# A change to a kernel

A Trainium2 kernel in raw Bass. Each change is traced through the code before it is run; then its result is given, and at the end why.

## The inputs

From the reference program:

~~~python
D_MODEL = 1024
BATCH = 1
SEQ = 1024
DEPTH = 1
GRID_W = 64
CTX_LEN = 256
HEAD_DIM = 64
DIFF_HEADS = 4
DIFF_V_DIM = 2 * HEAD_DIM
GQA_HEADS = 8
GQA_KV_HEADS = 2
MIX_WIDTH = DIFF_HEADS * DIFF_V_DIM + GQA_HEADS * HEAD_DIM
IN_SIZES = (DIFF_HEADS * 2 * HEAD_DIM, DIFF_HEADS * 2 * HEAD_DIM, DIFF_HEADS * DIFF_V_DIM,
            GQA_HEADS * HEAD_DIM, GQA_KV_HEADS * HEAD_DIM, GQA_KV_HEADS * HEAD_DIM)
IN_WIDTH = sum(IN_SIZES)
ROPE_THETA = 10000.0
Q_BLOCK = 128
N_EXPERTS = 64
N_GROUPS = 8
TOPK_GROUPS = 4
TOP_K = 8
EXPERT_DIM = 256
SHARED_DIM = 256
ROUTED_SCALE = 2.5
EXPERT_BLOCK = 256
N_MOD = 6
EPS = 1e-6
kernel_name = "hybrid_diffattn_gqa_moe_dit_block"
_drawn_inputs = setup_inputs
def setup_inputs(seed: int = 0) -> dict:
    key = jax.random.key(seed)
    ks = jax.random.split(key, 32)
    f32 = jnp.float32
    def nrm(k, shape, scale):
        return jax.random.normal(k, shape, f32) * scale
    def gain(k, shape):
        return 1.0 + 0.1 * jax.random.normal(k, shape, f32)
    L, D = DEPTH, D_MODEL
    return {
        "x": nrm(ks[0], (BATCH, SEQ, D), 1.0),
        "c": nrm(ks[1], (BATCH, D), 1.0),
        "ctx": nrm(ks[2], (BATCH, CTX_LEN, D), 1.0),
        "c_ctx": nrm(ks[3], (D,), 1.0),
        "w_mod": nrm(ks[4], (L, D, N_MOD * D), D ** -0.5),
        "b_mod": nrm(ks[5], (L, N_MOD * D), 0.02),
        "g_pre_mix": gain(ks[6], (L, D)),
        "g_post_mix": gain(ks[7], (L, D)),
        "w_in": nrm(ks[8], (L, D, IN_WIDTH), D ** -0.5),
        "q_norm_g": gain(ks[9], (L, HEAD_DIM)),
        "k_norm_g": gain(ks[10], (L, HEAD_DIM)),
        "lambda_q1": nrm(ks[11], (L, HEAD_DIM), 0.1),
        "lambda_k1": nrm(ks[12], (L, HEAD_DIM), 0.1),
        "lambda_q2": nrm(ks[13], (L, HEAD_DIM), 0.1),
        "lambda_k2": nrm(ks[14], (L, HEAD_DIM), 0.1),
        "subln_g": gain(ks[15], (L, DIFF_V_DIM)),
        "w_out": nrm(ks[16], (L, MIX_WIDTH, D), MIX_WIDTH ** -0.5),
        "g_pre_ffn": gain(ks[17], (L, D)),
        "g_post_ffn": gain(ks[18], (L, D)),
        "w_router": nrm(ks[19], (L, D, N_EXPERTS), D ** -0.5),
        "router_bias": nrm(ks[20], (L, N_EXPERTS), 0.01),
        "w_exp_gate": nrm(ks[21], (L, N_EXPERTS, D, EXPERT_DIM), D ** -0.5),
        "w_exp_up": nrm(ks[22], (L, N_EXPERTS, D, EXPERT_DIM), D ** -0.5),
        "w_exp_down": nrm(ks[23], (L, N_EXPERTS, EXPERT_DIM, D), EXPERT_DIM ** -0.5),
        "w_sh_gate": nrm(ks[24], (L, D, SHARED_DIM), D ** -0.5),
        "w_sh_up": nrm(ks[25], (L, D, SHARED_DIM), D ** -0.5),
        "w_sh_down": nrm(ks[26], (L, SHARED_DIM, D), SHARED_DIM ** -0.5),
    }
def setup_inputs(seed=0):
    import zlib
    import numpy as np
    out = dict(_drawn_inputs(seed))
    spreads = {}
    factors = {}
    for name, (base, spread) in spreads.items():
        noise = np.random.default_rng([zlib.crc32(name.encode()), seed]).standard_normal(out[name].shape)
        drawn = base * np.exp(spread * noise) if base else spread * noise
        out[name] = __import__('jax').numpy.asarray(drawn.astype(out[name].dtype))
    for name, factor in factors.items():
        out[name] = (out[name] * factor).astype(out[name].dtype)
    return out
~~~

## The kernel

This version passes the check below. Parts that the changes do not touch are left out, as marked.

~~~python
import math
from contextlib import ExitStack
import numpy as np
import concourse.bass as bass
from concourse import mybir
F32 = mybir.dt.float32
BF16 = mybir.dt.bfloat16
I32 = mybir.dt.int32
U32 = mybir.dt.uint32
ALU = mybir.AluOpType
ACT = mybir.ActivationFunctionType
AX = mybir.AxisListType
P = 128
D = 1024
KD = D // P
SEQ, CTX = 1024, 256
NT, NC = SEQ // P, CTX // P
KT_N = NT + NC
KEYS = SEQ + CTX
HD = 64
DH, GH, GKV = 4, 8, 2
NP = 8
NH = 2 * NP
QKW = 1664
NHEADS = QKW // HD
# ... lines 26 to 34 left out
DIFF_V = 2 * HD
# ... lines 36 to 38 left out
SCALE = HD ** -0.5
# ... lines 40 to 48 left out
def chain(eng, s, start=0):
    n = [0]
    def step(ins):
        n[0] += 1
        ins.then_inc(s, 1)
        eng.wait_ge(s, start + n[0])
    step.n = n
    return step
A1, B1, A1C, B1C, A2, B2, G1, G2 = range(8)
def modulation(b, a, ident, rows, nlam, mhalf, w_in, s_win):
    nc = b.nc
    SL, SW = 2, 512
    NS = 6 * D // SW
    with ExitStack() as ph:
# ... lines 63 to 70 left out
        lamv = b.sb(ph, "lambda_vecs", [P, 4, HD])
        lamj = b.sb(ph, "lambda_prod", [P, 2, HD])
# ... lines 73 to 93 left out
        def _(sp):
# ... lines 95 to 99 left out
            with sp.Fori(1, NS // SL) as i:
                for u in range(SL):
                    sp.wait_ge(s_prod, i * SL + (u - SL + 1))
                    sp.dma_start(ring[:, u], wm[:, :, ds(i * (SL * SW) + u * SW, SW)]).then_inc(s_slab[u], 16)
            sp.dma_start(w_in[:], a["w_in"][0].rearrange("(k p) n -> p k n", p=P)).then_inc(s_win, 16)
        @block.scalar
        def _(act):
            act.dma_start(ident[:], a["k_ident"]).then_inc(s_small, 16)
            act.dma_start(sel[:], a["k_select"]).then_inc(s_small, 16)
            act.dma_start(brow[:], a["b_mod"].broadcast_to([2, 6 * D])).then_inc(s_small, 16)
            for j, g in enumerate(("g_pre_mix", "g_post_mix", "g_pre_ffn", "g_post_ffn")):
                act.dma_start(grow[:, j], a[g].broadcast_to([2, D])).then_inc(s_small, 16)
            for j, v in enumerate(("lambda_q1", "lambda_k1", "lambda_q2", "lambda_k2")):
                act.dma_start(lamv[:, j], a[v].broadcast_to([P, HD])).then_inc(s_small, 16)
# ... lines 114 to 117 left out
            for n in range(1, 16, 2):
                act.wait_ge(s_bc, n + 1)
                r, h = divmod(n, 2)
                act.activation(rows[:, r, h * 512:(h + 1) * 512], ps[:, n % 8], ACT.Copy).then_inc(s_out, 1)
        @block.vector
        def _(dve):
# ... lines 124 to 128 left out
            nc.vector.tensor_tensor(silu[:].rearrange("p k c -> p c k"), sg[:], cs[:], ALU.mult).then_inc(s_silu, 1)
            dve.wait_ge(s_small, NSMALL * 16)
            step(nc.vector.tensor_tensor(lamj[:, 0], lamv[:, 0], lamv[:, 1], ALU.mult))
            step(nc.vector.tensor_tensor(lamj[:, 1], lamv[:, 2], lamv[:, 3], ALU.mult))
            nc.vector.tensor_reduce(lamt[:, 0:2], lamj[:], AX.X, ALU.add).then_inc(s_lam, 1)
# ... lines 134 to 137 left out
            with dve.Fori(0, NS // SL) as i:
                for u in range(SL):
                    dve.wait_ge(s_prod, i * SL + u + 1)
                    at = i * (SL * SW) + u * SW
                    nc.vector.tensor_tensor(mflat[:, ds(at, SW)], ps[0:2, u], brow[:, ds(at, SW)], ALU.add).then_inc(s_row, 1)
            dve.wait_ge(s_row, NS)
            nc.vector.scalar_tensor_tensor(mrow[:, 1], mrow[:, 1], 1.0, grow[:, 0], ALU.add, ALU.mult)
            nc.vector.scalar_tensor_tensor(mrow[:, 4], mrow[:, 4], 1.0, grow[:, 2], ALU.add, ALU.mult)
            nc.vector.tensor_tensor(mrow[:, 2], mrow[:, 2], grow[:, 1], ALU.mult)
            nc.vector.tensor_tensor(mrow[:, 5], mrow[:, 5], grow[:, 3], ALU.mult).then_inc(s_rows, 1)
# ... lines 148 to 152 left out
        def _(pe):
            pe.wait_ge(s_silu, 1)
            with pe.Fori(0, NS // SL) as i:
# ... lines 156 to 161 left out
                    for k in range(KD):
                        last = nc.tensor.matmul(ps[0:2, u], silu[:, k], ring[:, u, k], start=(k == 0), stop=(k == KD - 1))
                    last.then_inc(s_prod, 1)
            pe.wait_ge(s_rows, 1)
            srcs = [(1, 0), (0, 0), (1, 1), (0, 1), (4, 0), (3, 0), (2, 0), (5, 0)]
            for n in range(16):
                r, h = divmod(n, 2)
                src, who = srcs[r]
                if n >= 8:
                    pe.wait_ge(s_out, 8)
                nc.tensor.matmul(ps[:, n % 8], sel[:, who], mrow[:, src, h * 512:(h + 1) * 512],
                                 start=True, stop=True).then_inc(s_bc, 1)
def projections(b, a, ident, rows, mhalf, w_in, s_win, kT, vv, qT_d):
    nc = b.nc
    TURNS = KT_N // 2
    with ExitStack() as ph:
        xt = [b.sb(ph, f"x_tile{u}", [P, D]) for u in range(2)]
        hT = [b.sb(ph, f"hT{u}", [P, KD, P]) for u in range(2)]
        qk = b.sb(ph, "qk_rows", [P, QKW])
        t1 = b.sb(ph, "rope_a", [P, QKW])
        t2 = b.sb(ph, "rope_b", [P, QKW])
        rt = [b.sb(ph, f"rope_table{u}", [P, 2, HD]) for u in range(2)]
        junk = b.sb(ph, "square_out", [P, D], BF16)
        ssq = b.sb(ph, "sum_squares", [P, 2, 2])
        hss = b.sb(ph, "head_squares", [P, 32])
        gq = b.sb(ph, "q_gain", [P, HD])
        gk = b.sb(ph, "k_gain", [P, HD])
        qTs = b.sb(ph, "qT_stage", [P, NP, P])
        psT = b.pb(ph, "ps_transpose", [P, 3, 512])
        psC = b.pb(ph, "ps_chunk", [P, 5, 512])
        s_x = [b.sem(ph, f"x_loaded{u}") for u in range(2)]
        s_rt = [b.sem(ph, f"rope_loaded{u}") for u in range(2)]
        s_gain = b.sem(ph, "gain_loaded")
        s_sq = b.sem(ph, "sum_square")
        s_h = b.sem(ph, "h_ready")
        s_T = b.sem(ph, "group_transposed")
        s_Te = b.sem(ph, "group_out")
        s_ch = b.sem(ph, "chunk_done")
        s_che = b.sem(ph, "chunk_out")
        s_rh = b.sem(ph, "h_rstd")
        s_hv = b.sem(ph, "head_mean_square")
        s_rr = b.sem(ph, "head_rstd")
        s_pool = b.sem(ph, "p_pool")
        s_rope = b.sem(ph, "rope_done")
        s_qd = b.sem(ph, "qT_stored")
        s_dve = b.sem(ph, "p_dve")
        block = ph.enter_context(nc.Block())
# ... lines 209 to 216 stand in the diff
        @block.sync
        def _(sp):
            sp.dma_start(gq[:], a["q_norm_g"].broadcast_to([P, HD])).then_inc(s_gain, 16)
            sp.dma_start(gk[:], a["k_norm_g"].broadcast_to([P, HD])).then_inc(s_gain, 16)
# ... lines 221 to 241 stand in the diff
            def square(i, u):
                act.wait_ge(s_x[u], i * 16 + 16)
                if not (isinstance(i, int) and i + u == 0):
                    act.wait_ge(s_sq, i * 2 + u)
                act.activation(junk[:], xt[u][:], ACT.Square, scale=D ** -0.5, accum_out=ssq[:, u, 0:1]).then_inc(s_sq, 1)
            def out_h(i, u):
                for g in range(2):
                    act.wait_ge(s_T, i * NGR + (HG[u] + g + 1))
# ... lines 250 to 255 stand in the diff
                if c == 1 and u == 0 and not (isinstance(i, int) and i == 0):
                    act.wait_ge(s_rope, i * 2)
                for o, w, kind, at in CH[c][2]:
                    src = psC[:, c, o:o + w]
                    if kind == "gq":
                        src = src.rearrange("p (a j d) -> p a j d", a=2, d=HD)
                        dst = qk[:, at:at + w].rearrange("p (j a d) -> p a j d", a=2, d=HD)
                    elif kind == "qk":
                        dst = qk[:, at:at + w]
                    else:
# ... lines 266 to 303 stand in the diff
                pool.wait_ge(s_sq, i * 2 + (u + 1))
                nc.gpsimd.tensor_tensor(ssq[:, u, 1:2], ssq[:, u, 0:1], mhalf[:, 16:17], ALU.add).then_inc(s_pool, 1)
                pool.wait_ge(s_pool, own)
                nc.gpsimd.tensor_tensor(ssq[:, u, 1:2], ssq[:, u, 1:2], mhalf[:, 0:1], ALU.pow).then_inc(s_rh, 1)
            def rstd_heads(i, u, own):
                pool.wait_ge(s_hv, i * 2 + (u + 1))
                nc.gpsimd.tensor_tensor(hss[:, 16:26], hss[:, 0:10], mhalf[:, 16:26], ALU.add).then_inc(s_pool, 1)
                pool.wait_ge(s_pool, own)
                nc.gpsimd.tensor_tensor(hss[:, 16:26], hss[:, 16:26], mhalf[:, 0:10], ALU.pow).then_inc(s_rr, 1)
            def turn(i, last):
                rstd_heads(i, 0, i * 4 + 3)
                if not last:
                    rstd_h(i + 1, 0, i * 4 + 4)
                    rstd_h(i + 1, 1, i * 4 + 5)
                rstd_heads(i, 1, i * 4 + (4 if last else 6))
            rstd_h(0, 0, 1)
            rstd_h(0, 1, 2)
            with pool.Fori(0, TURNS - 1) as i:
                turn(i, False)
# ... lines 323 to 329 stand in the diff
                ra, rb = (A1C, B1C) if isinstance(i, int) and i == 0 else (A1, B1)
                step(nc.vector.scalar_tensor_tensor(xt[u][:], xt[u][:], sc, rows[:, ra], ALU.mult, ALU.mult))
# ... lines 332 to 340 stand in the diff
                    step(nc.vector.scalar_tensor_tensor(J, X, 1.0 / HD, X, ALU.mult, ALU.mult))
                    ins = nc.vector.tensor_reduce(hss[:, hs:hs + nh], J, AX.X, ALU.add)
                ins.then_inc(s_hv, 1)
                dve.wait_ge(s_rr, i * 2 + (u + 1))
                for at, nh, gain, hs in normed:
                    X = qk[:, at:at + nh * HD].rearrange("p (h d) -> p h d", d=HD)
                    r = hss[:, 16 + hs:16 + hs + nh]
# ... lines 348 to 365 stand in the diff
                if not last:
# ... lines 367 to 381 stand in the diff
                if isinstance(i, int) and i * NGR + n < 3:
                    return
                pe.wait_ge(s_Te, i * NGR + (n - 2))
            def t_h(i, u):
                pe.wait_ge(s_h, i * 2 + (u + 1))
                for g in range(2):
                    bank_free(i, HG[u] + g)
                    for k in range(4):
                        c = (4 * g + k) * P
                        last = nc.tensor.transpose(psT[:, (HG[u] + g) % 3, k * P:(k + 1) * P], xt[u][:, c:c + P], ident[:])
# ... lines 392 to 397 stand in the diff
                        pe.wait_ge(s_che, i * 10 + (5 * (u - 1) + c + 1))
                    for k in range(KD):
                        last = nc.tensor.matmul(psC[:, c, 0:w], hT[u][:, k], w_in[:, k, src:src + w],
                                                start=(k == 0), stop=(k == KD - 1))
                    last.then_inc(s_ch, 1)
# ... lines 403 to 423 stand in the diff
    with ExitStack() as ph:
        qT = b.sb(ph, "qT", [P, NP, P])
        pr = b.sb(ph, "probs", [P, 2, KEYS])
        pT = b.sb(ph, "probsT", [P, 2, KT_N, P])
        mx = b.sb(ph, "chunk_max", [P, 4, 4])
        nb = b.sb(ph, "neg_max", [P, 4])
        sm = b.sb(ph, "chunk_sum", [P, 4, 4])
        rs = b.sb(ph, "row_scale", [P, 8])
        o1 = b.sb(ph, "o_first", [P, DIFF_V])
        o2 = b.sb(ph, "o_diff", [P, DIFF_V])
        oj = b.sb(ph, "o_square", [P, DIFF_V])
        ob = b.sb(ph, "o_tile", [P, D])
        sg = b.sb(ph, "sub_gain", [P, DIFF_V])
        psS = b.pb(ph, "ps_scores", [P, 3, 512])
        psP = b.pb(ph, "ps_probsT", [P, 3, 512])
        psO = b.pb(ph, "ps_out", [P, 2, 512])
        s_q = [b.sem(ph, f"qT_loaded{h}") for h in range(2)]
        s_g = b.sem(ph, "sub_gain_loaded")
        s_qk = b.sem(ph, "scores_chunk")
        s_nb = b.sem(ph, "neg_max_ready")
        s_exp = b.sem(ph, "probs_chunk")
        s_tp = b.sem(ph, "probsT_chunk")
        s_pta = b.sem(ph, "probsT_by_act")
        s_ptd = b.sem(ph, "probsT_by_dve")
        s_pv = b.sem(ph, "pv_done")
        s_of = b.sem(ph, "o_bank_read")
        s_ov = b.sem(ph, "o_mean_square")
        s_or = b.sem(ph, "o_rstd")
        s_ob = b.sem(ph, "o_part")
        s_od = b.sem(ph, "o_stored")
        s_obfree = b.sem(ph, "o_tile_free")
        s_carry = b.sem(ph, "a_carry")
        s_dve = b.sem(ph, "a_dve")
        block = ph.enter_context(nc.Block())
        C3 = 3 * NH
        def half(tile, h):
            return qT_d[ds(tile, 1)].rearrange("o p n -> (o p) n")[:, h * 512:(h + 1) * 512]
        @block.sync
        def _(sp):
            sp.dma_start(sg[:], a["subln_g"].broadcast_to([P, DIFF_V])).then_inc(s_g, 16)
            for h in range(2):
                sp.dma_start(qT[:, 4 * h:4 * h + 4].rearrange("p j n -> p (j n)"), half(NC, h)).then_inc(s_q[h], 16)
            with sp.Fori(0, NT - 1) as i:
                for h in range(2):
                    sp.wait_ge(s_qk, i * C3 + (h + 1) * (C3 // 2))
                    sp.dma_start(qT[:, 4 * h:4 * h + 4].rearrange("p j n -> p (j n)"), half(i + (NC + 1), h)).then_inc(s_q[h], 16)
        @block.gpsimd
        def _(pool):
            pool.sem_inc(s_obfree, 1)
            with pool.Fori(0, NT) as i:
# ... lines 474 to 478 left out
                pool.sem_inc(s_carry, 1)
                pool.dma_start(o_d[ds(i * P, P), :], ob[:]).then_inc(s_od, 16)
                pool.wait_ge(s_od, i * 16 + 16)
                pool.sem_inc(s_obfree, 1)
        @block.scalar
        def _(act):
            act.sem_inc(s_exp, 3)
            with act.Fori(0, NT) as i:
# ... lines 487 to 492 left out
                for k in range(NH):
                    for j in (0, 2):
                        o, w = CW[j]
                        act.wait_ge(s_tp, i * C3 + (3 * k + j + 1))
                        act.activation(pT[:, k % 2, o // P:(o + w) // P], psP[:, j, 0:w].rearrange("p (t n) -> p t n", n=P),
                                       ACT.Copy).then_inc(s_pta, 1)
# ... lines 499 to 501 left out
        def _(dve):
            dve.sem_inc(s_of, 2)
            dve.wait_ge(s_g, 16)
            first = chain(dve, s_dve)
            first(nc.vector.tensor_scalar_mul(sg[:], sg[:], 1.0 - LAM_INIT))
            STEPS = NH * 3 + DH * (2 + 3) + GH * 2
            with dve.Fori(0, NT) as i:
                step = chain(dve, s_dve, i * STEPS + 1)
                def maxes(k):
                    for j, (o, w) in enumerate(CW):
                        dve.wait_ge(s_qk, i * C3 + (3 * k + j + 1))
                        ins = nc.vector.reduce_max(mx[:, k % 4, j:j + 1], psS[:, j, 0:w], AX.X)
                        if j == 1:
                            step(ins)
                    step(ins)
                    step(nc.vector.reduce_max(mx[:, k % 4, 3:4], mx[:, k % 4, 0:3], AX.X))
                    nc.vector.tensor_scalar_mul(nb[:, k % 4:k % 4 + 1], mx[:, k % 4, 3:4], -SCALE).then_inc(s_nb, 1)
                def finish(k):
# ... lines 520 to 527 left out
                    elif p < DH:
                        step(nc.vector.tensor_tensor(rs[:, 2:3], r, nlam[:], ALU.mult))
                        dve.wait_ge(s_of, i * NH + (k + 2))
                        nc.vector.scalar_tensor_tensor(o2[:], psO[:, k % 2, 0:DIFF_V], rs[:, 2:3], o1[:], ALU.mult, ALU.add).then_inc(s_of, 1)
                        dve.wait_ge(s_of, i * NH + (k + 3))
                        nc.vector.tensor_tensor_reduce(out=oj[:], in0=o2[:], in1=o2[:], scale=1.0 / DIFF_V, scalar=EPS,
                                                       op0=ALU.mult, op1=ALU.add, accum_out=rs[:, 3:4]).then_inc(s_ov, 1)
                        dve.wait_ge(s_or, i * DH + (p + 1))
                        nc.vector.scalar_tensor_tensor(ob[:, p * DIFF_V:(p + 1) * DIFF_V], o2[:], rs[:, 5:6], sg[:],
                                                       ALU.mult, ALU.mult).then_inc(s_ob, 1)
                    else:
                        j = p - DH
                        at = 512 + (j + 4 * h) * HD
                        nc.vector.tensor_scalar_mul(ob[:, at:at + HD], psO[:, k % 2, 0:HD], r).then_inc(s_of, 1)
# ... lines 542 to 553 left out
                assert step.n[0] == STEPS, step.n[0]
        @block.tensor
        def _(pe):
            with pe.Fori(0, NT) as i:
                def qk_(k):
# ... lines 559 to 562 left out
                    for j, (o, w) in enumerate(CW):
                        pe.wait_ge(s_exp, i * C3 + (3 * k + j + 1))
                        nc.tensor.matmul(psS[:, j, 0:w], qT[h * HD:(h + 1) * HD, p], kT[h * HD:(h + 1) * HD, kp, o:o + w],
                                         start=True, stop=True).then_inc(s_qk, 1)
                qk_(0)
                for k in range(NH):
# ... lines 569 to 576 left out
                    c, w = (p * DIFF_V, DIFF_V) if p < DH else (512 + h * HD, HD)
# ... lines 578 to 588 left out
def output_and_router(b, a, ident, rows, mhalf, x1, entry, mask, o_d, h2_d, y_d):
    nc = b.nc
    TURNS = NT // 2
    with ExitStack() as ph:
# ... lines 593 to 628 left out
        def _(sp):
# ... lines 630 to 632 left out
            with sp.Fori(0, TURNS - 1) as i:
                for u in range(2):
                    sp.wait_ge(S["T"], i * GR + (GO[u] + 2))
                    sp.dma_start(ot[u][:], o_d[ds(i * (2 * P) + (2 + u) * P, P), :]).then_inc(s_o[u], 16)
                    sp.wait_ge(S["x1"], i * 2 + (u + 1))
                    sp.dma_start(xr[u][:], a["tokens"][ds(i * (2 * P) + (CTX + (2 + u) * P), P), :]).then_inc(s_xr[u], 16)
        @block.gpsimd
        def _(pool):
            with pool.Fori(0, TURNS) as i:
                for u in range(2):
                    m = ms[:, u]
                    pool.wait_ge(S["sqP"], i * 4 + (2 * u + 2))
                    nc.gpsimd.tensor_tensor(m[:, 2:3], m[:, 0:1], m[:, 1:2], ALU.add).then_inc(S["pool"], 1)
                    pool.wait_ge(S["pool"], i * 6 + (3 * u + 1))
                    nc.gpsimd.tensor_tensor(m[:, 3:4], m[:, 2:3], mhalf[:, 16:17], ALU.add).then_inc(S["pool"], 1)
# ... lines 648 to 650 left out
                    nc.gpsimd.tensor_tensor(m[:, 6:7], m[:, 5:6], mhalf[:, 16:17], ALU.add).then_inc(S["pool"], 1)
# ... lines 652 to 654 left out
                    pool.sem_inc(S["carry"], 1)
                    pool.dma_start(h2_d[ds(i * (2 * P) + u * P, P), :], h2[u][:]).then_inc(S["h2_stored"], 16)
                for u in range(2):
                    pool.wait_ge(S["yout"], i * 2 + (u + 3))
                    pool.sem_inc(S["carry"], 1)
                    pool.dma_start(y_d[ds(i * (2 * P) + u * P, P), :], yb[u][:]).then_inc(S["y_stored"], 16)
                pool.wait_ge(S["h2_stored"], i * 32 + 32)
                pool.wait_ge(S["y_stored"], i * 32 + 32)
                pool.sem_inc(S["hold"], 1)
        @block.scalar
        def _(act):
# ... lines 666 to 670 left out
            act.dma_start(bias[:], a["router_bias"].broadcast_to([P, E])).then_inc(S["weights"], 16)
            act.sem_inc(S["Te"], 2)
            act.sem_inc(S["yout"], 2)
            act.sem_inc(S["expR"], 1)
            with act.Fori(0, TURNS) as i:
                def out_T(dst, n, w=4):
                    act.wait_ge(S["T"], i * GR + (n + 1))
                    act.activation(dst, psT[:, n % 2, 0:w * P].rearrange("p (k n) -> p k n", n=P), ACT.Copy).then_inc(S["Te"], 1)
                def squares(u):
# ... lines 680 to 685 left out
                    act.activation(junk[:], x1[:, ds(i * 2 + u, 1)].rearrange("p o n -> p (o n)"), ACT.Square,
# ... lines 687 to 693 left out
                def y_out(u):
                    for h in range(2):
                        act.wait_ge(S["down"], i * 4 + (2 * u + h + 1))
                        ins = act.activation(yb[u][:, h * 512:(h + 1) * 512], psY[:, 2 * u + h], ACT.Copy)
                    ins.then_inc(S["yout"], 1)
# ... lines 699 to 715 left out
        def _(dve):
            STEPS = 2 * (2 + 3 + 23)
            dve.sem_inc(S["hold"], 1)
            dve.sem_inc(S["act"], 1)
            dve.wait_ge(S["weights"], NW * 16)
            with dve.Fori(0, TURNS) as i:
                step = chain(dve, S["dve"], i * STEPS)
                def residual(u):
                    X = x1[:, ds(i * 2 + u, 1)].rearrange("p o n -> p (o n)")
# ... lines 725 to 727 left out
                    step(nc.vector.scalar_tensor_tensor(tmp[:], Y, ms[:, u, 4:5], rows[:, G1], ALU.mult, ALU.mult))
                    nc.vector.tensor_tensor(X, tmp[:], xr[u][:], ALU.add).then_inc(S["x1"], 1)
                    dve.wait_ge(S["rs2"], i * 2 + (u + 1))
                    dve.wait_ge(S["x1"], i * 2 + (u + 1))
                    step(nc.vector.scalar_tensor_tensor(tmp[:], X, ms[:, u, 7:8], rows[:, A2], ALU.mult, ALU.mult))
                    if u == 0:
                        dve.wait_ge(S["hold"], i + 1)
                    nc.vector.tensor_tensor(h2[u][:].rearrange("p (k q) -> p q k", k=KD), tmp[:].rearrange("p (q k) -> p q k", k=KD),
                                            rows[:, B2].rearrange("p (q k) -> p q k", k=KD), ALU.add).then_inc(S["h2"], 1)
                def shared_act(u):
# ... lines 738 to 740 left out
                    step(nc.vector.tensor_tensor(gb[:], gb[:], psG[:, 0:FE], ALU.mult))
                    nc.vector.tensor_tensor(ga[u][:], gb[:], psG[:, FE:2 * FE], ALU.mult).then_inc(S["act"], 1)
                def route(u):
                    def steph(ins):
                        step(ins)
                        dve.sem_inc(S["carry"], 1)
# ... lines 747 to 750 left out
                    steph(nc.vector.tensor_tensor(sel, s, bias[:], ALU.add))
                    for g in range(NG):
                        ins = nc.vector.max(g8[:, g], sel[:, g * 8:(g + 1) * 8])
                    step(ins)
                    steph(nc.vector.tensor_tensor(r8[:, 0], g8[:, :, 0], g8[:, :, 1], ALU.add))
# ... lines 756 to 759 left out
                    step(nc.vector.tensor_scalar(r8[:, 4], r8[:, 3], -1.0, BIG, ALU.add, ALU.mult))
                    v3 = lambda t: t.rearrange("p (g e) -> p g e", g=NG)
                    gm = r8[:, 3].unsqueeze(2).broadcast_to([P, NG, 8])
                    pen = r8[:, 4].unsqueeze(2).broadcast_to([P, NG, 8])
                    step(nc.vector.tensor_tensor(v3(m), v3(sel), gm, ALU.mult))
                    steph(nc.vector.tensor_tensor(v3(m), v3(m), pen, ALU.add))
# ... lines 766 to 768 left out
                    M = mask[:, ds(i * 2 + u, 1)].rearrange("p o e -> p (o e)")
                    nc.vector.tensor_copy(M, rw[:, 3])
                    step(nc.vector.tensor_tensor_reduce(out=W, in0=s, in1=rw[:, 3], scale=1.0, scalar=0.0, op0=ALU.mult,
                                                        op1=ALU.add, accum_out=r8[:, 1, 0:1]))
                    step(nc.vector.reciprocal(r8[:, 1, 1:2], r8[:, 1, 0:1]))
                    step(nc.vector.tensor_scalar(W, W, r8[:, 1, 1:2], ROUTED_SCALE, ALU.mult, ALU.mult))
                    EN = entry[:, ds(i * 2 + u, 1)].rearrange("p o e c -> p (o e) c")
                    for c in range(3):
                        step(nc.vector.tensor_copy(rwb[:, c], W))
                        ins = nc.vector.tensor_copy(EN[:, :, 2 + c], rwb[:, c])
                        if c < 2:
                            step(nc.vector.tensor_tensor(W, W, rwb[:, c], ALU.subtract))
                    ins.then_inc(S["routed"], 1)
# ... lines 782 to 787 left out
                assert step.n[0] == STEPS, step.n[0]
        @block.tensor
        def _(pe):
            pe.wait_ge(S["weights"], NW * 16)
            with pe.Fori(0, TURNS) as i:
# ... lines 793 to 835 left out
def routing_tables(b, a, ident, entry, mask, rank, tab):
    nc = b.nc
    with ExitStack() as ph:
        before = b.sb(ph, "before", [P, P])
# ... lines 840 to 862 left out
        def _(pool):
# ... lines 864 to 867 left out
            nc.gpsimd.tensor_copy(entry[:, :, :, 1].rearrange("p t e -> p (t e)"), part[:].broadcast_to([P, NT * E]))
        @block.vector
        def _(dve):
# ... lines 871 to 878 left out
            step(nc.vector.scalar_tensor_tensor(rk, ps[:], 1.0, mf, ALU.add, ALU.mult))
            step(nc.vector.tensor_scalar_add(rk, rk, -1.0))
            cf, nbk, cum, ne, od, cmp, t0, t1, t2, t3 = (w[:, j] for j in range(10))
# ... lines 882 to 885 left out
            step(nc.vector.tensor_tensor_scan(cum, one[:], nbk, 0.0, ALU.mult, ALU.add))
            step(nc.vector.tensor_scalar_min(ne, nbk, 1.0))
            step(nc.vector.tensor_tensor_scan(od, one[:], ne, 0.0, ALU.mult, ALU.add))
# ... lines 889 to 892 left out
            step(nc.vector.tensor_tensor(t0, cmp, nbk, ALU.mult))
            step(nc.vector.tensor_tensor(t1, cmp, ne, ALU.mult))
            step(nc.vector.reduce_sum(cl[:, 0:1], cmp, AX.X))
            step(nc.vector.reduce_sum(st, t0, AX.X))
            step(nc.vector.reduce_sum(cl[:, 2:3], t1, AX.X))
            step(nc.vector.tensor_tensor(cl[:, 1:2], part[:], st, ALU.subtract))
            step(nc.vector.tensor_scalar_min(cl[:, 1:2], cl[:, 1:2], 8.0))
            step(nc.vector.tensor_scalar(t2, od, part[:], None, ALU.is_le))
            step(nc.vector.reduce_sum(cl[:, 3:4], t2, AX.X))
            step(nc.vector.tensor_scalar_add(p3, part[:], -(WS - 1.0)))
            step(nc.vector.tensor_scalar(t3, od, p3, None, ALU.is_le))
            step(nc.vector.tensor_tensor(t3, t3, nbk, ALU.mult))
# ... lines 905 to 908 left out
            for c in range(6):
                nc.vector.tensor_copy(tab[0:1, c, 0:P], pt[0:1, c // 3, (c % 3) * P:(c % 3 + 1) * P])
                step(nc.vector.tensor_copy(tab[0:1, c, P:P + 8],
                                           pt[0:1, c // 3, (c % 3 + 1) * P - 1:(c % 3 + 1) * P].broadcast_to([1, 8])))
# ... lines 913 to 932 left out
def experts(b, a, ident, entry, rank, tab, h2_d, y_d):
    nc = b.nc
    RING = 8
    with ExitStack() as ph:
# ... lines 937 to 966 left out
        def read(eng, c, at, hi):
            return eng.value_load(tab[0:1, c, ds(at, 1)], min_val=0, max_val=hi)
        def blocks(eng, body):
            turns = eng.value_load(tab[0:1, 5, 2:3], min_val=1, max_val=NBLK // 2)
            with eng.Fori(0, turns) as i:
# ... lines 972 to 975 left out
        def _(sp):
# ... lines 977 to 979 left out
            def load(n, u):
                e = read(sp, 3, n, E - 1)
                sp.dma_start(wgu[:, u, :, 0:FE], a["w_exp_gate"][0, ds(e, 1)].rearrange("o (p k) n -> (o p) k n", k=KD)).then_inc(s_w[u], 16)
                sp.dma_start(wgu[:, u, :, FE:], a["w_exp_up"][0, ds(e, 1)].rearrange("o (p k) n -> (o p) k n", k=KD)).then_inc(s_w[u], 16)
                sp.dma_start(wdn[:, u], a["w_exp_down"][0, ds(e, 1)].rearrange("o (k p) n -> p (o k) n", p=P)).then_inc(s_w[u], 16)
            load(0, 0)
            with sp.Fori(0, E // WS) as i:
                for u in range(WS):
                    n = i * WS + (u + 1)
                    with sp.If(n < loaded):
# ... lines 990 to 993 left out
                        sp.sem_inc(S["landed"], 1)
            for u in range(WS):
                with sp.If(((loaded + (WS - 1)) & (WS - 1)) == u):
                    sp.wait_ge(s_w[u], ((loaded + (WS - 1)) // WS) * 48)
                    sp.sem_inc(S["landed"], 1)
        @block.gpsimd
        def _(pool):
            def gather(n, u, first=False):
                pool.wait_ge(S["tok"], n + 1)
                if not first:
                    pool.wait_ge(S["xT"], n * 2 - 2)
                pool.sem_inc(S["carry"], 1)
                pool.indirect_dma_start(xg[u][:], None, h2_d, bass.IndirectOffsetOnAxis(ap=ti[u][:, 0:1], axis=0),
                                        bounds_check=SEQ - 1).then_inc(s_gather[u], 16)
            def body(i, n, u):
                gather(n + 3, 1 - u)
                pool.wait_ge(S["scat"], n * 16 + 16)
                pool.sem_inc(S["scatok"], 1)
                pool.wait_ge(S["y0"], n + 2)
                pool.wait_ge(S["y1"], n + 2)
                pool.sem_inc(S["carry"], 1)
                pool.indirect_dma_start(y_d, bass.IndirectOffsetOnAxis(ap=si[u][:, 0:1], axis=0), yb[u][:], None,
                                        bounds_check=SEQ + P - 1, compute_op=ALU.add).then_inc(S["scat"], 16)
# ... lines 1017 to 1019 left out
            pool.sem_inc(S["scatok"], 1)
# ... lines 1021 to 1028 left out
        def _(act):
            def out_x(n):
                for g in range(2):
                    act.wait_ge(S["xT"], n * 2 + (g + 1))
                    act.activation(hT[:, 4 * g:4 * g + 4], psX[:, g].rearrange("p (k n) -> p k n", n=P), ACT.Copy).then_inc(S["hT"], 1)
# ... lines 1034 to 1036 left out
            def out_a(n):
                act.wait_ge(S["aTp"], n + 1)
                act.activation(aT[:], psA[:, 0:2 * P].rearrange("p (k n) -> p k n", n=P), ACT.Copy).then_inc(S["aT"], 1)
            def body(i, n, u):
# ... lines 1041 to 1044 left out
                act.activation(yb[u][:, 0:512], psY[:, 0], ACT.Copy, scale=wn[:, u:u + 1]).then_inc(S["y0"], 1)
                out_a(n + 1)
            act.sem_inc(S["y0"], 1)
# ... lines 1048 to 1053 left out
        def _(dve):
            HEAD, STEPS = 1 + 4 * 6 + 3, 3 + 6 + 1
            dve.wait_ge(S["const"], 32)
            dve.sem_inc(S["y1"], 1)
            first = chain(dve, S["dve"])
            first(nc.vector.tensor_scalar_add(part[:, 1:2], part[:, 0:1], float(SEQ)))
            def one_hot(n, head=False):
# ... lines 1061 to 1064 left out
                nc.vector.tensor_tensor(oh[:], count[:, ds(j * P, P)].unsqueeze(1).broadcast_to([P, NT, P]),
                                        rank[:, :, ds(e, 1)].broadcast_to([P, NT, P]), ALU.is_equal).then_inc(S["oh"], 1)
            def indices(n, turn, u, step, head=False):
# ... lines 1068 to 1070 left out
                at = n & (RING - 1)
                W, T = wr[:, ds(at, 1)], sr[:, ds(at, 1)]
                step(nc.vector.scalar_tensor_tensor(tk[:, 0:1], pc[:, 0:1], float(P), pc[:, 1:2], ALU.mult, ALU.add))
                step(nc.vector.tensor_scalar(tk[:, 1:2], pc[:, NPC - 1:NPC], -1.0, 1.0, ALU.mult, ALU.add))
                step(nc.vector.tensor_tensor(tk[:, 1:2], tk[:, 1:2], part[:, 1:2], ALU.mult))
                step(nc.vector.tensor_tensor(T, tk[:, 0:1], tk[:, 1:2], ALU.add))
                step(nc.vector.tensor_tensor(tk[:, 2:3], pc[:, 2:3], pc[:, 3:4], ALU.add))
                step(nc.vector.tensor_tensor(W, tk[:, 2:3], pc[:, 4:5], ALU.add))
                if not head:
                    dve.wait_ge(s_gather[u], turn * 16)
                nc.vector.tensor_copy(ti[u][:], tk[:, 0:1]).then_inc(S["tok"], 1)
            def gate(n, step):
# ... lines 1083 to 1085 left out
                step(nc.vector.tensor_tensor(gb[:], gb[:], psG[:, 0:FE], ALU.mult))
                nc.vector.tensor_tensor(ga[:], gb[:], psG[:, FE:2 * FE], ALU.mult).then_inc(S["act"], 1)
            def body(i, n, u):
                step = chain(dve, S["dve"], n * STEPS + HEAD)
                dve.wait_ge(S["scatok"], n + 1)
                step(nc.vector.tensor_copy(wn[:, u:u + 1], wr[:, ds(n & (RING - 1), 1)]))
                nc.vector.tensor_copy(si[u][:], sr[:, ds(n & (RING - 1), 1)]).then_inc(S["target"], 1)
# ... lines 1093 to 1097 left out
                assert step.n[0] == STEPS
            one_hot(0, True)
            indices(0, 0, 0, first, True)
            one_hot(1)
            indices(1, 0, 1, first, True)
            one_hot(2)
            indices(2, 1, 0, first)
            one_hot(3)
            gate(0, first)
            indices(3, 1, 1, first)
            one_hot(4)
            assert first.n[0] == HEAD
            blocks(dve, body)
        @block.tensor
        def _(pe):
            def pieces(n, head=False):
# ... lines 1114 to 1117 left out
                for t in range(NT):
                    last = nc.tensor.matmul(psI[:, 0:NPC], oh[:, t], entry[:, t, ds(e, 1)].rearrange("p o c -> p (o c)"),
                                            start=(t == 0), stop=(t == NT - 1))
                last.then_inc(S["pieces"], 1)
            def t_x(turn, u):
                pe.wait_ge(s_gather[u], turn * 16 + 16)
# ... lines 1124 to 1128 left out
            def gate_up(n):
# ... lines 1130 to 1132 left out
                for k in range(KD):
                    last = nc.tensor.matmul(psG[:], hT[:, k], wgu[:, ds(q & (WS - 1), 1), k].rearrange("p o n -> p (o n)"),
                                            start=(k == 0), stop=(k == KD - 1))
                last.then_inc(S["gu"], 1)
            def down(n):
# ... lines 1138 to 1141 left out
                for h in range(2):
                    for k in range(2):
                        last = nc.tensor.matmul(psY[:, h], aT[:, k], wdn[:, ds(q & (WS - 1), 1), k, h * 512:(h + 1) * 512].rearrange("p o n -> p (o n)"),
# ... lines 1145 to 1157 left out
            pe.sem_inc(S["dn"], 1)
# ... lines 1159 to 1167 left out
def final(b, a, rows, mhalf, x1, y_d, out):
    nc = b.nc
    with ExitStack() as ph:
# ... lines 1171 to 1197 left out
        def _(pool):
            for t in range(NT):
                pool.wait_ge(s_sq, t + 1)
                nc.gpsimd.tensor_tensor(ms[:, 1, t:t + 1], ms[:, 0, t:t + 1], mhalf[:, 16:17], ALU.add).then_inc(s_pool, 1)
# ... lines 1202 to 1204 left out
        def _(dve):
            step = chain(dve, s_dve)
            for t in range(NT):
                dve.wait_ge(s_rs, t + 1)
                step(nc.vector.scalar_tensor_tensor(yt[:, t], yt[:, t], ms[:, 2, t:t + 1], rows[:, G2], ALU.mult, ALU.mult))
                nc.vector.tensor_tensor(yt[:, t], yt[:, t], x1[:, t], ALU.add).then_inc(s_o, 1)
def ds(start, size):
    return bass.ds(start, size)
def program(nc, a, out):
    b = Build(nc)
    qT_d = nc.dram_tensor("qT_scratch", [KT_N, P, NP * P], F32).ap()
# ... lines 1216 to 1218 left out
    with ExitStack() as top:
# ... lines 1220 to 1224 left out
        with ExitStack() as kv:
            with ExitStack() as ph:
# ... lines 1227 to 1230 left out
                projections(b, a, ident, rows, mhalf, w_in, s_win, kT, vv, qT_d)
            attention(b, a, ident, nlam, mhalf, kT, vv, qT_d, o_d)
# ... lines 1233 to 1241 left out
def rope_table():
    n = HD // 4
# ... lines 1244 to 1246 left out
    t = np.zeros((KEYS, 2, HD), np.float32)
# ... lines 1248 to 1251 left out
def kernel(**inputs):
# ... lines 1253 to 1255 left out
    host = {k: np.ascontiguousarray(v) for k, v in inputs.items() if k not in ("x", "ctx")}
    host["tokens"] = np.concatenate([np.asarray(inputs["ctx"])[0], np.asarray(inputs["x"])[0]], axis=0)
# ... lines 1258 to 1264 left out
    host["k_count"] = np.ascontiguousarray(np.broadcast_to(np.arange(9 * P, dtype=np.float32), (P, 9 * P)))
# ... lines 1266 to 1275 left out
~~~

## The check

Each version is built for the chip and then run in the instruction-level simulator with its race detector on. The run must end, and the outputs must be finite and agree with the reference within bounds. A version can fail by a data race, a semaphore race, a deadlock, NaN or inf, wrong values, a read of memory that it has not written, or a refusal by the build. The simulator fills memory that was never written with NaN and refuses most reads of bytes that still belong to an earlier tile. The race detector takes semaphore waits and drains, with what follows from them, as order. Queue order serves between TensorE's matmuls and transposes, except in the row-tile case below; on another engine it does not order a compute instruction's write after an earlier compute instruction's read, whatever the distance. It also counts as data races, when nothing orders them, two engines on one PSUM bank and 32-partition quadrant, reads included; two matmuls from different row tiles of one tiling mode into one bank and quadrant; and two Pool instructions in which different Q7 cores both read or both write the same 16 partitions, the cores being counted from each operand's start partition. A wait on an engine's compute instruction covers its earlier compute instructions. Most reads of SBUF or PSUM bytes last written under another tensor's name are refused, padding included.

## Change 1, to the kernel above

~~~diff
--- before.py
+++ after.py
@@ -209,8 +209,10 @@
         CH = [(1024, 512, [(0, 512, "v", 0)]), (512, 512, [(0, 512, "qk", 1024)]),
               (2048, 256, [(0, 128, "qk", 1536), (128, 128, "v", 512)]),
               (0, 512, [(0, 512, "qk", 0)]), (1536, 512, [(0, 512, "gq", 512)])]
-        HG, QG = (0, 2), (4, 8)
+        HG, QG = (0, 6), (2, 8)
         NGR = 12
+        def first_qk(i, u):
+            return TURNS * NGR + 4 * u if isinstance(i, int) and i == TURNS - 1 else (i + 1) * NGR + QG[u]
         QKG = [([1024 + j * P for j in range(4)], "k", 0), ([1536], "k", 4),
                ([j * P for j in range(4)], "q", 0), ([512 + j * P for j in range(4)], "q", 4)]
         xa, rope = a["tokens"], a["k_rope"]
@@ -221,21 +223,25 @@
             for u in range(2):
                 sp.dma_start(xt[u][:], xa[u * P:(u + 1) * P, :]).then_inc(s_x[u], 16)
                 sp.dma_start(rt[u][:], rope[u * P:(u + 1) * P]).then_inc(s_rt[u], 16)
-            def turn(i, last):
-                if not last:
-                    for u in range(2):
-                        sp.wait_ge(s_T, i * NGR + (HG[u] + 2))
-                        sp.dma_start(xt[u][:], xa[ds(i * (2 * P) + (2 + u) * P, P), :]).then_inc(s_x[u], 16)
+            def store(i, u):
+                sp.wait_ge(s_Te, first_qk(i, u) + 4)
+                sp.dma_start(qT_d[ds(i * 2 + u, 1)].rearrange("o p n -> (o p) n"),
+                             qTs[:].rearrange("p j n -> p (j n)")).then_inc(s_qd, 16)
+            def turn(i, first=False):
                 for u in range(2):
-                    if not last:
-                        sp.wait_ge(s_rope, i * 2 + (u + 1))
-                        sp.dma_start(rt[u][:], rope[ds(i * (2 * P) + (2 + u) * P, P)]).then_inc(s_rt[u], 16)
-                    sp.wait_ge(s_Te, i * NGR + (QG[u] + 4))
-                    sp.dma_start(qT_d[ds(i * 2 + u, 1)].rearrange("o p n -> (o p) n"),
-                                 qTs[:].rearrange("p j n -> p (j n)")).then_inc(s_qd, 16)
-            with sp.Fori(0, TURNS - 1) as i:
-                turn(i, False)
-            turn(TURNS - 1, True)
+                    sp.wait_ge(s_T, i * NGR + (HG[u] + 2))
+                    sp.dma_start(xt[u][:], xa[ds(i * (2 * P) + (2 + u) * P, P), :]).then_inc(s_x[u], 16)
+                    if not first:
+                        store(i - 1, u)
+                for u in range(2):
+                    sp.wait_ge(s_rope, i * 2 + (u + 1))
+                    sp.dma_start(rt[u][:], rope[ds(i * (2 * P) + (2 + u) * P, P)]).then_inc(s_rt[u], 16)
+            turn(0, True)
+            with sp.Fori(1, TURNS - 1) as i:
+                turn(i)
+            for t in (TURNS - 2, TURNS - 1):
+                for u in range(2):
+                    store(t, u)
             sp.wait_ge(s_qd, KT_N * 16)
         @block.scalar
         def _(act):
@@ -250,6 +256,9 @@
                     act.activation(hT[u][:, 4 * g:4 * g + 4], psT[:, (HG[u] + g) % 3].rearrange("p (k n) -> p k n", k=4),
                                    ACT.Copy).then_inc(s_Te, 1)
             def out_chunk(i, u, c):
+                if isinstance(i, int) and i == 0 and c >= 3:
+                    act.sem_inc(s_che, 1)
+                    return
                 act.wait_ge(s_ch, i * 10 + (5 * u + c + 1))
                 if c == 1 and u == 1:
                     act.wait_ge(s_rope, i * 2 + 1)
@@ -266,38 +275,41 @@
                         dst = vv[:, ds(i * 2 + u, 1), at:at + w].rearrange("p o n -> p (o n)")
                     ins = act.activation(dst, src, ACT.Copy)
                 ins.then_inc(s_che, 1)
-            def out_qk(i, u):
+            def out_qk(i, u, first=False):
                 for g, (cols, kind, at) in enumerate(QKG):
-                    n = QG[u] + g
-                    act.wait_ge(s_T, i * NGR + (n + 1))
+                    n = g + (4 * u if isinstance(i, int) and i == TURNS - 1 else QG[u])
+                    act.wait_ge(s_T, first_qk(i, u) + (g + 1))
                     w = len(cols) * P
                     src = psT[:, n % 3, 0:w].rearrange("p (k n) -> p k n", n=P)
                     if kind == "k":
                         dst = kT[:, at:at + len(cols), ds(i * (2 * P) + u * P, P)]
                     else:
                         dst = qTs[:, at:at + 4]
-                        if at == 0 and not (isinstance(i, int) and i == 0 and u == 0):
+                        if at == 0 and (u == 1 or not first):
                             act.wait_ge(s_qd, i * 32 + 16 * u)
                     act.activation(dst, src, ACT.Copy).then_inc(s_Te, 1)
-            def turn(i, last):
-                out_h(i, 0)
-                for c in range(5):
-                    out_chunk(i, 0, c)
-                out_h(i, 1)
-                if not last:
-                    square(i + 1, 0)
-                for c in range(5):
-                    out_chunk(i, 1, c)
-                    if c == 2 and not last:
-                        square(i + 1, 1)
-                out_qk(i, 0)
-                out_qk(i, 1)
+            def turn(i, first=False, second=False, last=False):
+                for u in range(2):
+                    out_h(i, u)
+                    if u == 1 and not last:
+                        square(i + 1, 0)
+                    if first:
+                        act.sem_inc(s_Te, 4)
+                    else:
+                        out_qk(i - 1, u, second)
+                    for c in range(5):
+                        out_chunk(i, u, c)
+                        if c == 2 and u == 1 and not last:
+                            square(i + 1, 1)
             square(0, 0)
             square(0, 1)
-            turn(0, False)
-            with act.Fori(1, TURNS - 1) as i:
-                turn(i, False)
-            turn(TURNS - 1, True)
+            turn(0, first=True)
+            turn(1, second=True)
+            with act.Fori(2, TURNS - 1) as i:
+                turn(i)
+            turn(TURNS - 1, last=True)
+            out_qk(TURNS - 1, 0)
+            out_qk(TURNS - 1, 1)
         @block.gpsimd
         def _(pool):
             def rstd_h(i, u, own):
@@ -323,7 +335,7 @@
             turn(TURNS - 1, True)
         @block.vector
         def _(dve):
-            STEPS = 2 * (1 + 6 + 1)
+            HEAD, STEPS = 3, 2 * (1 + 6 + 1)
             def make_h(step, u, i):
                 dve.wait_ge(s_rh, i * 2 + (u + 1))
                 sc = ssq[:, u, 1:2]
@@ -332,9 +344,14 @@
                 nc.vector.tensor_tensor(xt[u][:], xt[u][:], rows[:, rb], ALU.add).then_inc(s_h, 1)
             def rotary(step, u, i):
                 dve.wait_ge(s_che, i * 10 + (5 * u + 5))
-                if not (isinstance(i, int) and i == 0 and u == 0):
-                    dve.wait_ge(s_T, i * NGR + (QG[0] + 4 if u else 0))
-                normed = [(1536, 2, gk, 8), (512, 8, gq, 0)]
+                ctx = isinstance(i, int) and i == 0
+                if u == 1:
+                    dve.wait_ge(s_T, first_qk(i, 0) + 4)
+                elif not ctx:
+                    dve.wait_ge(s_T, i * NGR + (QG[1] + 4))
+                normed = [(1536, 2, gk, 8), (512, 8, gq, 0)][:1 if ctx else 2]
+                at0 = 1024 if ctx else 0
+                nh0 = (QKW - at0) // HD
                 for at, nh, gain, hs in normed:
                     X = qk[:, at:at + nh * HD].rearrange("p (h d) -> p h d", d=HD)
                     J = t2[:, at:at + nh * HD].rearrange("p (h d) -> p h d", d=HD)
@@ -348,18 +365,18 @@
                     step(nc.vector.tensor_tensor(X, X, r.unsqueeze(2).broadcast_to([P, nh, HD]), ALU.mult))
                     step(nc.vector.tensor_tensor(X, X, gain[:].unsqueeze(1).broadcast_to([P, nh, HD]), ALU.mult))
                 dve.wait_ge(s_rt[u], i * 16 + 16)
-                cosb = rt[u][:, 0:1, :].broadcast_to([P, NHEADS, HD])
-                nc.vector.tensor_tensor(t1[:].rearrange("p (h d) -> p h d", d=HD),
-                                        qk[:].rearrange("p (h d) -> p h d", d=HD), cosb, ALU.mult)
+                cosb = rt[u][:, 0:1, :].broadcast_to([P, nh0, HD])
+                nc.vector.tensor_tensor(t1[:, at0:].rearrange("p (h d) -> p h d", d=HD),
+                                        qk[:, at0:].rearrange("p (h d) -> p h d", d=HD), cosb, ALU.mult)
                 for f in range(2):
-                    X5 = qk[:].rearrange("p (h f s d) -> p f h s d", f=2, s=2, d=16)[:, f]
-                    T5 = t2[:].rearrange("p (h f s d) -> p f h s d", f=2, s=2, d=16)[:, f]
+                    X5 = qk[:, at0:].rearrange("p (h f s d) -> p f h s d", f=2, s=2, d=16)[:, f]
+                    T5 = t2[:, at0:].rearrange("p (h f s d) -> p f h s d", f=2, s=2, d=16)[:, f]
                     S5 = rt[u][:, 1, :].rearrange("p (f s d) -> p f s d", f=2, s=2)[:, f]
                     for s_ in range(2):
                         ins = nc.vector.tensor_tensor(T5[:, :, s_], X5[:, :, 1 - s_],
-                                                      S5[:, s_:s_ + 1].broadcast_to([P, NHEADS, 16]), ALU.mult)
+                                                      S5[:, s_:s_ + 1].broadcast_to([P, nh0, 16]), ALU.mult)
                 step(ins)
-                nc.vector.tensor_tensor(t1[:], t1[:], t2[:], ALU.add).then_inc(s_rope, 1)
+                nc.vector.tensor_tensor(t1[:, at0:], t1[:, at0:], t2[:, at0:], ALU.add).then_inc(s_rope, 1)
             def turn(i, last, base):
                 step = chain(dve, s_dve, base)
                 rotary(step, 0, i)
@@ -367,15 +384,17 @@
                     make_h(step, 0, i + 1)
                     make_h(step, 1, i + 1)
                 rotary(step, 1, i)
-                assert step.n[0] == (14 if last else STEPS), step.n[0]
+                assert step.n[0] == (10 if isinstance(i, int) and i == 0 else 14 if last else STEPS), step.n[0]
             dve.wait_ge(s_gain, 32)
             step = chain(dve, s_dve)
+            nc.vector.memset(t1[:, 0:1024], 0.0)
+            step(nc.vector.memset(hss[:], 1.0))
             make_h(step, 0, 0)
             make_h(step, 1, 0)
-            turn(0, False, 2)
+            turn(0, False, HEAD)
             with dve.Fori(1, TURNS - 1) as i:
-                turn(i, False, i * STEPS + 2)
-            turn(TURNS - 1, True, (TURNS - 1) * STEPS + 2)
+                turn(i, False, i * STEPS + (HEAD - 6))
+            turn(TURNS - 1, True, (TURNS - 1) * STEPS + (HEAD - 6))
         @block.tensor
         def _(pe):
             def bank_free(i, n):
@@ -392,6 +411,9 @@
                     last.then_inc(s_T, 1)
             def chunks(i, u):
                 for c, (src, w, _) in enumerate(CH):
+                    if isinstance(i, int) and i == 0 and c >= 3:
+                        pe.sem_inc(s_ch, 1)
+                        continue
                     if c == 0:
                         pe.wait_ge(s_Te, i * NGR + (HG[u] + 2))
                     if not (isinstance(i, int) and i == 0 and u == 0):
@@ -403,21 +425,25 @@
             def t_qk(i, u):
                 pe.wait_ge(s_rope, i * 2 + (u + 1))
                 for g, (cols, _, _) in enumerate(QKG):
-                    n = QG[u] + g
-                    bank_free(i, n)
+                    n = g + (4 * u if isinstance(i, int) and i == TURNS - 1 else QG[u])
+                    pe.wait_ge(s_Te, first_qk(i, u) + (g - 2))
                     for k, c in enumerate(cols):
                         last = nc.tensor.transpose(psT[:, n % 3, k * P:(k + 1) * P], t1[:, c:c + P], ident[:])
                     last.then_inc(s_T, 1)
-            def turn(i):
+            def turn(i, first=False):
                 for u in range(2):
                     t_h(i, u)
+                    if first:
+                        pe.sem_inc(s_T, 4)
+                    else:
+                        t_qk(i - 1, u)
                     chunks(i, u)
-                t_qk(i, 0)
-                t_qk(i, 1)
             pe.wait_ge(s_win, 16)
-            turn(0)
+            turn(0, True)
             with pe.Fori(1, TURNS) as i:
                 turn(i)
+            t_qk(TURNS - 1, 0)
+            t_qk(TURNS - 1, 1)
 def attention(b, a, ident, nlam, mhalf, kT, vv, qT_d, o_d):
     nc = b.nc
     CW = [(0, 512), (512, 512), (1024, 256)]
~~~

### Trace

1. Hunks in order.
 - `HG, QG = (0, 6), (2, 8)`, plus `first_qk`: the group numbering on `s_T`/`s_Te` changes, and with it the `psT` bank, n % 3.
 - SP: the `qT_d` store of turn i moves to turn i+1, and turn 0 is peeled.
 - ACT `out_chunk`: for i == 0, c >= 3 it does only `act.sem_inc(s_che, 1)`.
 - ACT `out_qk` and `turn`: the q/k drain is delayed by one turn; turn 0 does `act.sem_inc(s_Te, 4)`.
 - DVE: `rotary` for context handles columns 1024 up; memsets of `t1[:, 0:1024]` and `hss`; the step bases change.
 - PE: `pe.sem_inc(s_ch, 1)` replaces the skipped chunks; `pe.sem_inc(s_T, 4)` replaces the missing `t_qk`; two tail calls follow the loop.

2. Do group numbers match on PE and ACT? TURNS = 5.
 - PE turn 0: groups 0,1, then +4, then 6,7, then +4, total 12.
 - Turn 1: 12,13 from `t_h(1,0)`, 14..17 from `t_qk(0,0)` (`first_qk(0,0)` = 14), 18,19, then 20..23.
 - Tail: `first_qk(4,0)` = 60 and `first_qk(4,1)` = 64, so the totals reach 68.
 - Banks: `n` is g+2 or g+8 (mod 3 both 2), and 14 % 3 = 2; in the tail 60 % 3 = 0 and 64 % 3 = 1 = 4 % 3. PE and ACT use the same n, and reuse waits are n - 2 in final counts. The numbering closes.

3. Is the delayed pipeline deadlocked? Take middle turn i = 2.
 - `rotary(2,0)` waits `s_T` 36, that is through `t_qk(1,1)`. That needs `rotary(1,1)`, which needs 30 = `first_qk(1,0)+4`, after `t_h(2,0)`. The input of `t_h(2,0)` comes from `make_h(2,0)`, which DVE runs before `rotary(1,1)`.
 - SP in turn 2 loads `xt[0]` at `s_T` >= 26, stores tile (1,0) at `s_Te` >= 30, loads `xt[1]` at 32, stores (1,1) at 36, and only then waits on `s_rope`.
 - ACT `out_qk(1,1)` waits `s_qd` 48, which is the store of (1,0), already issued in that SP turn. ACT `square(3,0)` sits before it and needs only the `xt[0]` load.
 - Last turn: `rotary(4,1)` waits 64, supplied by the first tail call, whose input is `s_rope` 9. The last stores are tiles of turns 3 and 4, in the order ACT needs.
 - No cycle appears in the counts.

4. Are skipped q columns initialised? For context, `t_qk(0,u)` still transposes columns 0..1023 of `t1`. They come from `nc.vector.memset(t1[:, 0:1024], 0.0)`, covered by the completion wait on the following `step(nc.vector.memset(hss[:], 1.0))` before `s_rope`. Pool reads `hss[:, 0:10]`; columns 0..7 hold 1.0, columns 8..9 the reductions. `t2` and `qk` are read only from column 1024 in turn 0. No unwritten read.

5. Step counts: HEAD = 3 is memset + two `make_h`. Turn 0 has 2*(1+3+1) = 10 steps, ending at 13. Turn 1 base is 16 + 3 - 6 = 13. Turn 4 has 14 steps against its assert. These agree.

6. Next, the bare increments. `t_h(0,0)` on PE issues four transposes ending in `last.then_inc(s_T, 1)`, then four more ending likewise, and directly after comes `pe.sem_inc(s_T, 4)`. Does anything hold the increment until the transposes complete? Between them stands no wait: `bank_free` returns for n < 3, and no drain is printed. The Trainium skill's PSUM page says that a semaphore operation runs on the sequencer, which waits only for earlier instructions to be dispatched, so such an increment is no completion signal.

7. Who waits on that count? ACT `out_h(0,0)` waits `s_T` >= 1 and >= 2, meant for the two transposed groups. SP `turn(0, True)` waits `s_T` >= 2 before it overwrites `xt[0]` by DMA. With the bare +4, `s_T` can be 4 with neither transpose group finished. Both waits can be met by different increments, and the guarded accesses (`psT` read, `xt[0]` overwrite) are then open.

8. Same question on ACT. `out_h(0,0)` issues two activations with `.then_inc(s_Te, 1)`, then `act.sem_inc(s_Te, 4)`. PE `chunks(0,0)` has `pe.wait_ge(s_Te, 2)` before reading `hT[0]`. The bare 4 can meet it while the copies into `hT[0]` are running.

9. Chunks. On PE, c = 0,1,2 each add 1 to `s_ch`, then two bare increments follow; ACT waits 1, 2, 3 for them. With only chunk 0 finished, 1 + 2 = 3 can meet the wait for chunk 2. On ACT, `s_che` likewise: three counted activations plus two bare increments, while PE in `chunks(0,1)` waits 1, 2, 3 to reuse `psC` banks 0..2. The wait at 5 in `rotary(0,0)` needs all of them and is sound.

10. Could older bare increments show that this ordering is honoured? The printed ones stand at a block's start (`act.sem_inc(s_exp, 3)`, `dve.sem_inc(s_of, 2)`), before the engine's own increments of that semaphore, or behind a wait (`pool.wait_ge(s_od, ...)` then `pool.sem_inc(s_obfree, 1)`). None trails an unfinished instruction that increments the same semaphore. They settle nothing here.

11. Weighing. Layout, counts, step bases, zero fill and pipeline order hold. The remaining weakness is in turn 0: bare increments on `s_T`, `s_Te`, `s_ch` and `s_che` right behind unfinished increments of the same semaphore, with lower thresholds waited on elsewhere. The earliest are the `s_T` waits at 1 and 2. The forecast is a semaphore race. A data race on `psT` or `hT` would be its consequence. A pass would require the bare increment to fire after the engine's earlier instructions complete.

Verdict before the run: it fails with a semaphore race (chance of passing: 24 in 100).

### Result

The version read memory that it had not written, or went out of bounds.

~~~text
RuntimeError: Attempt to read data for psum tensor ps_transpose (id: 2) accessed memory that's potentially conflicting with
  - ps_mod (line 46, 
~~~

## Trying a fix

Step 7 found it: the bare `pe.sem_inc(s_T, 4)` meets ACT's waits at 1 and 2, so ACT reads `ps_transpose` (id 2) where `ps_mod` (line 46) still owns the bytes. Steps 8 and 9 name the same slip on `s_Te`, `s_ch`, `s_che`.

~~~diff
--- before.py
+++ after.py
@@ -258,4 +258,5 @@
             def out_chunk(i, u, c):
                 if isinstance(i, int) and i == 0 and c >= 3:
+                    act.wait_ge(s_che, 5 * u + c)
                     act.sem_inc(s_che, 1)
                     return
@@ -295,4 +296,5 @@
                         square(i + 1, 0)
                     if first:
+                        act.wait_ge(s_Te, HG[u] + 2)
                         act.sem_inc(s_Te, 4)
                     else:
@@ -413,4 +415,5 @@
                 for c, (src, w, _) in enumerate(CH):
                     if isinstance(i, int) and i == 0 and c >= 3:
+                        pe.wait_ge(s_ch, 5 * u + c)
                         pe.sem_inc(s_ch, 1)
                         continue
@@ -435,4 +438,5 @@
                     t_h(i, u)
                     if first:
+                        pe.wait_ge(s_T, HG[u] + 2)
                         pe.sem_inc(s_T, 4)
                     else:
~~~

Each engine now waits for its own counted instructions before it adds the bare counts: 2 and 8 on `s_T` and `s_Te`, then 3, 4, 8 and 9 on `s_ch` and `s_che`. All are reached by instructions already issued, so no cycle arises, and totals stay 12 and 10. The thresholds then mean completed work. What weighs against it is a fault elsewhere in the delayed pipeline that the early stop hid, though its counts recount cleanly. Chance of passing: 86 in 100.

The patched version passed the check.

The run confirms that the held increments close every failure the check can see; the patched version was not run on a chip. It is a cure: each bare count now follows completed work. It gives up some run-ahead, since PE and ACT stand in turn 0 until their own instructions finish. The waits on `s_Te`, `s_ch` and `s_che` were not tested alone.

## Why change 1 failed

The deciding rule is the Trainium skill's, on its PSUM page: an increment run on the sequencer waits only for earlier instructions to be dispatched. Before the change every count on these four semaphores came from a completing instruction, so none could run ahead of the work. A chip can be harmed too: the increment can fire with the transposes in flight, and ACT can then copy old PSUM contents into `hT[0]`.

The trace in hindsight. Steps 6 and 7 reached the right lines, but step 11 named the wrong first failure: "The forecast is a semaphore race." It assumed without checking that an early `psT` read would show only as a race. The check refuses most reads of bytes last written under another name. These are the first reads of `psT`, and `modulation` had printed writes to `ps[:, n % 8]` over all eight banks, so the refused read could be foreseen.

Step 4 closed with "No unwritten read" after looking only at `t1`, `t2`, `hss` and `qk`, never at PSUM.

The counts in steps 2, 3 and 5 hold on recount. The further faults of steps 8 and 9 were real by the same rule, but no run shows them failing alone. The patched version puts a wait in front of each of those increments as well.

To carry over. When skipped work is replaced by a bare increment, check whether unfinished instructions feed the same semaphore, and whether the increment, alone or with other counts, can meet a threshold that was meant for them. If so, ask what the early reader would find, including a previous phase's PSUM contents under another name.
